# A change to a kernel

A Trainium2 kernel in Tile. Each change is traced through the code before it is run; then its result is given, and at the end why.

## The inputs

From the reference program:

~~~python
D_MODEL = 2048
BATCH = 1
SEQ = 256
DEPTH = 2
GRID_W = 64
CTX_LEN = 256
EPS = 1e-6
NA_HEADS = 16
NA_HEAD_DIM = 128
NA_WIDTH = NA_HEADS * NA_HEAD_DIM
NA_KH = 8
NA_KW = 16
SSD_HEAD_DIM = 64
SSD_WIDTH = D_MODEL
SSD_HEADS = SSD_WIDTH // SSD_HEAD_DIM
SSD_GROUPS = 8
SSD_HPG = SSD_HEADS // SSD_GROUPS
SSD_STATE = 128
SSD_CONV = 5
SSD_CHUNK = 128
SSD_XBC = SSD_WIDTH + 2 * SSD_GROUPS * SSD_STATE
SC_WIDTH = D_MODEL
SC_CONV = 3
MIX_WIDTH = NA_WIDTH + SSD_WIDTH
COL_Q = 0
COL_GATE_A = COL_Q + NA_WIDTH
COL_Z = COL_GATE_A + NA_WIDTH
COL_K = COL_Z + SSD_WIDTH
COL_V = COL_K + NA_WIDTH
COL_XBC = COL_V + NA_WIDTH
COL_DT = COL_XBC + SSD_XBC
EVEN_IN = COL_DT + 2 * SSD_HEADS
ODD_IN = 4 * SC_WIDTH
N_EVEN = (DEPTH + 1) // 2
N_ODD = DEPTH // 2
kernel_name = 'hybrid_natten_ssd_shortconv_dit'
_drawn_inputs = setup_inputs
def setup_inputs(seed: int = 0) -> dict:
    key = jax.random.key(seed)
    ks = jax.random.split(key, 21)
    nrm = jax.random.normal
    dt0 = jnp.exp(jax.random.uniform(ks[11], (N_EVEN, 2, SSD_HEADS), minval=float(np.log(1e-3)), maxval=float(np.log(1e-1))))
    return {
        'x': nrm(ks[0], (BATCH, SEQ, D_MODEL), jnp.float32),
        'c': nrm(ks[1], (BATCH, D_MODEL), jnp.float32),
        'ctx': nrm(ks[2], (BATCH, CTX_LEN, D_MODEL), jnp.float32),
        'c_ctx': nrm(ks[3], (D_MODEL,), jnp.float32),
        'ada_w': nrm(ks[4], (DEPTH, D_MODEL, 3 * D_MODEL), jnp.float32) * (0.5 * D_MODEL ** -0.5),
        'ada_b': nrm(ks[5], (DEPTH, 3 * D_MODEL), jnp.float32) * 0.02,
        'norm_g': 1.0 + 0.05 * nrm(ks[6], (DEPTH, D_MODEL), jnp.float32),
        'na_ssd_w_in': nrm(ks[7], (N_EVEN, D_MODEL, EVEN_IN), jnp.float32) * D_MODEL ** -0.5,
        'ssd_conv_w': nrm(ks[8], (N_EVEN, SSD_CONV, SSD_XBC), jnp.float32) * SSD_CONV ** -0.5,
        'ssd_conv_b': nrm(ks[9], (N_EVEN, SSD_XBC), jnp.float32) * 0.02,
        'ssd_a_log': jnp.log(jax.random.uniform(ks[10], (N_EVEN, 2, SSD_HEADS), minval=1.0, maxval=16.0)),
        'ssd_dt_bias': dt0 + jnp.log(-jnp.expm1(-dt0)),
        'ssd_d': 1.0 + 0.1 * nrm(ks[12], (N_EVEN, SSD_HEADS), jnp.float32),
        'ssd_norm_g': 1.0 + 0.05 * nrm(ks[13], (N_EVEN, SSD_WIDTH), jnp.float32),
        'q_norm_g': 1.0 + 0.05 * nrm(ks[14], (N_EVEN, NA_HEAD_DIM), jnp.float32),
        'k_norm_g': 1.0 + 0.05 * nrm(ks[15], (N_EVEN, NA_HEAD_DIM), jnp.float32),
        'na_rpb': nrm(ks[16], (N_EVEN, NA_HEADS, 2 * NA_KH - 1, 2 * NA_KW - 1), jnp.float32) * 0.1,
        'na_ssd_w_out': nrm(ks[17], (N_EVEN, MIX_WIDTH, D_MODEL), jnp.float32) * MIX_WIDTH ** -0.5,
        'sc_w_in': nrm(ks[18], (N_ODD, D_MODEL, ODD_IN), jnp.float32) * D_MODEL ** -0.5,
        'sc_conv_w': nrm(ks[19], (N_ODD, SC_CONV, SC_WIDTH), jnp.float32) * SC_CONV ** -0.5,
        'sc_w_out': nrm(ks[20], (N_ODD, SC_WIDTH, D_MODEL), jnp.float32) * SC_WIDTH ** -0.5,
    }
def setup_inputs(seed=0):
    import zlib
    import numpy as np
    out = dict(_drawn_inputs(seed))
    spreads = {}
    factors = {'ctx': 3.036,
     'ssd_conv_b': 8.0,
     'ssd_d': 7.602,
     'ssd_norm_g': 4.706,
     'q_norm_g': 8.0,
     'k_norm_g': 8.0,
     'na_rpb': 64.0}
    for name, (base, spread) in spreads.items():
        noise = np.random.default_rng([zlib.crc32(name.encode()), seed]).standard_normal(out[name].shape)
        drawn = base * np.exp(spread * noise) if base else spread * noise
        out[name] = jnp.asarray(drawn.astype(out[name].dtype))
    for name, factor in factors.items():
        out[name] = (out[name] * factor).astype(out[name].dtype)
    return out
~~~

## The kernel

This version passes the check below. Parts that the changes do not touch are left out, as marked.

~~~python
from collections import defaultdict, deque
from contextlib import ExitStack
import concourse.bass as bass
import concourse.tile as tile
from concourse import mybir
from concourse._compat import with_exitstack
F32 = mybir.dt.float32
F32R = mybir.dt.float32r
AF = mybir.ActivationFunctionType
ALU = mybir.AluOpType
AX = mybir.AxisListType
D = 2048
# ... lines 13 to 29 left out
class Plan:
# ... lines 31 to 47 left out
    def ready(self, aps):
        return max((self.w[k] for a in aps for k in self.keys(a)), default=0.0)
# ... lines 50 to 55 left out
    def cost(self, e, op, i, ins, outs):
        n = max(self.size(a) for a in ins + outs)
        if e == "PE":
            n, cols = self.size(outs[0]), outs[0].ap[0][1]
# ... lines 60 to 120 left out
def kernel_body(ctx: ExitStack, tc, x, cx, ada0, w0, adaT, w_in, w_out, sc_in, sc_out, rpb, small, const,
# ... lines 122 to 128 left out
    V, S, G, T, DMA = nc.vector, nc.scalar, nc.gpsimd, nc.tensor, nc.sync
    DMA2 = nc.scalar
    plan = Plan()
    E = plan.add
    def st(shape, tag, dt=F32, name=None):
        return sb.tile(list(shape), dt, tag=tag, name=name or tag, bufs=1)
    def drt(shape, name):
        return dr.tile(list(shape), F32, name="dram_" + name)
    GEM = (range(0, 16), range(16, 48), range(48, 64))
    NTMP, NHALF, NRAW, NW = 9, 8, 5, 3
    free_t = [st([128, 512], f"tmp{k}") for k in range(NTMP)]
    free_h = [st([128, 256], f"half{k}") for k in range(NHALF)]
    free_b = [pj.tile([128, 512], F32, tag=f"bank{k}", name=f"bank{k}", bufs=1) for k in range(8)]
# ... lines 142 to 161 left out
    two = lambda ap: ap.rearrange("p (a b) -> p a b", a=2)
    four = lambda ap: ap.rearrange("p (a b) -> p a b", a=4)
    def mm(o, l, r, start, stop):
        E(T.matmul(o, l, r, start=start, stop=stop, skip_group_check=True))
# ... lines 166 to 291 left out
    def give(pool, *bs):
        pool.extend(bs)
    W_ = lambda eng, *aps, nb=0: (eng, aps, nb)
    when = lambda f: ("if", f, 0)
# ... lines 296 to 300 left out
    C_ = lambda n: cs_[:, _coff[n][0]:_coff[n][1]]
    ident, strip, mask, mid, mhalf = C_("ident"), C_("strip"), C_("mask"), C_("mid"), C_("mhalf")
# ... lines 303 to 305 left out
    RAW, HL = {}, {}
# ... lines 307 to 311 left out
    def issue():
        while (loads or later) and (free_r or (loads and callable(loads[0]))):
# ... lines 314 to 316 left out
            if later and (not loads or (ngem[0] < loads[0][7] and len(RAW) - ngem[0] >= 5 - loads[0][7])):
                kind, key, w, r0, nb, c0, n = later.popleft()
                ngem[0] += 1
            elif loads:
                kind, key, w, r0, nb, c0, n, _ = loads.popleft()
# ... lines 322 to 363 left out
        E(V.tensor_tensor(out=Lo, in0=v, in1=H.bitcast(F32), op=ALU.subtract))
# ... lines 365 to 420 left out
    def q_proj(w, c0, nc_, rows=D):
        room[0] = 2 if w is w_in and c0 >= COL_K else 1
        nb = 1024 // nc_
        for r0 in range(0, rows, nb * 128):
# ... lines 425 to 442 left out
    E(V.scalar_tensor_tensor(out=cth, in0=cth, scalar=1.0, in1=sm[:, 0:32], op0=ALU.add, op1=ALU.mult))
    csil = st([128, 32], "csil")
    E(V.tensor_scalar(out=csil, in0=cth, scalar1=0.5, scalar2=None, op0=ALU.mult))
# ... lines 446 to 482 left out
    for r0 in (0, 1024):
# ... lines 484 to 502 left out
        E(V.tensor_scalar(out=o, in0=s, scalar1=1.0 / n, scalar2=eps, op0=ALU.mult, op1=ALU.add))
        E(G.tensor_tensor(out=o, in0=o, in1=mhalf[:, :w], op=ALU.pow))
    XS = {}
    ssq = st([128, 16], "ssq")
    def x_load(t):
        src = x if t < 2 else cx
        r0 = (t % 2) * 128
# ... lines 510 to 517 left out
    E(V.tensor_scalar(out=bs1, in0=P_("ab0")[:, 16:32], scalar1=1.0, scalar2=None, op0=ALU.add))
# ... lines 519 to 533 left out
        E(V.tensor_reduce(out=rx[:, t:t + 1], in_=ssq[:, 4 * t:4 * t + 4], axis=AX.X, op=ALU.add))
# ... lines 535 to 544 left out
        ps = bank()
# ... lines 546 to 573 left out
    def mm_ws(ps, actH, actL, H, Lo, n, first, last):
        for b in range(H.shape[-1] // 128):
# ... lines 576 to 581 left out
            mm(o, H[:, bb], actL[:, :n], False, False)
            mm(o, Lo[:, bb], actH[:, :n], False, last)
            if n == 512 or b % 2:
                pump()
    def chunk(kb0, kind, ps, first, last, lhs=None):
# ... lines 587 to 598 left out
    def proj(nc_, kind, ps, nxt, leave=False):
# ... lines 600 to 611 left out
    def ada_gen():
        bc = lambda ap: ap.unsqueeze(2).to_broadcast([128, 2, 2])
        for j in range(8):
            k2 = slice(2 * j, 2 * j + 2)
            for part, dst in ((0, A0), (1, S0)):
                if part and j in DOTS:
                    yield when(lambda: ("S", j) in got)
                    continue
                ps = None
                for q in range(4):
                    key = ("ada", j, part, q)
                    w_ = 2 if j == 0 else 4
                    if q % w_ == 0:
                        ks = [("ada", j, part, q + i) for i in range(w_)]
                        yield when(lambda: all(k in RAW for k in ks))
                        yield W_("PE", *[RAW[k][1] for k in ks], nb=0 if ps is not None else 1)
                    if ps is None:
                        ps = bank()
                    raw, v = RAW.pop(key)
                    for g in range(4):
                        mm(ps[32 * g:32 * g + 32, :256], cpad[:, 4 * q + g, :], v[:, g, :], q == 0, q == 3)
# ... lines 633 to 637 left out
                yield W_("PE", Rt)
# ... lines 639 to 643 left out
                E(V.tensor_reduce(out=p2, in_=ps[:, 256:].rearrange("p (b g c) -> p b c g", b=2, c=32)[:, :, 0:2, :],
                                  axis=AX.X, op=ALU.add))
# ... lines 646 to 651 left out
            for ts in ((0, 1), (2,), (3,)) if j == 0 else ((0, 1, 2, 3),):
                yield when(lambda: all(("xm", t, j) in got for t in ts))
                spans = [(k, slice(max(256 * k, 128 * ts[0]), min(256 * k + 256, 128 * ts[-1] + 128)))
                         for k in range(2) if {2 * k, 2 * k + 1} & set(ts)]
                o = slice(128 * ts[0], 128 * ts[-1] + 128)
                for kb in (2 * j, 2 * j + 1):
                    if j:
                        yield when(lambda: need[0] >= j or plan.t["DVE"] <= plan.t["PE"] + 600)
# ... lines 660 to 679 left out
                    give(free_t, hf)
# ... lines 681 to 693 left out
    def part_gen(j, key, t, o, p):
        yield when(lambda: j == 0 or ("part", j - 1, key, t) in got)
# ... lines 696 to 702 left out
    mrow, crow = drt([2, D], "mrow"), drt([2, D], "crow")
# ... lines 704 to 708 left out
    def rows_out(col, dst, n=16):
        yield W_("PE", col, nb=1)
        ps = bank()
# ... lines 712 to 716 left out
        E(DMA2.dma_start(dst, rowt[:n, :]))
    in_rows = lambda r: r.rearrange("(b c) -> b c", c=128)
    def dot_gen():
        yield when(lambda: "crow" in got and all(("xm", t, 7) in got for t in (2, 3)) and need[0] >= 2)
        full = []
        for c in range(2):
            yield W_("SP", crow)
            full.append(st([128, D], ("KT", "KL")[c], name=f"full{c}"))
            E(DMA.dma_start(full[c], crow[c].partition_broadcast(128)))
        part_ = statk.rearrange("p (b c h) -> p b c h", b=4, c=2)
        for j in DOTS:
            for q in range(4):
                yield when(lambda: ("dot", j, q) in RAW)
                raw = RAW["dot", j, q][0]
                yield when(lambda: need[0] >= j or plan.ready([raw]) + 2000 <= plan.t["DVE"])
# ... lines 732 to 736 left out
                RAW.pop(("dot", j, q))
                give_raw(raw)
                issue()
            k2 = slice(2 * j, 2 * j + 2)
            yield W_("DVE", statk)
            S_ = S0[:, k2, :]
# ... lines 743 to 748 stand in the diff
        yield when(lambda: ("S", DOTS[-1]) in got)
        for q, blocks in enumerate(GEM):
            for h in range(2):
# ... lines 752 to 761 stand in the diff
                    issue()
            yield W_("DVE", gp)
            p2 = lambda lo, n: (gp[:, 0, lo:lo + n], gp[:, 1, lo:lo + n])
            if q == 1:
                a, b = p2(16, 32)
                o = M1.rearrange("p r b -> p (r b)")
# ... lines 768 to 782 left out
    def rows_(j, key, t, ps, HLo, first, last):
        for k in range(2):
            kb = 2 * j + k
            tt = slice(t * 128, (t + 1) * 128)
            mm(ps, hH[kb][:, tt], HLo[0][:, k], first and k == 0, False)
            mm(ps, hL[kb][:, tt], HLo[0][:, k], False, False)
            mm(ps, hH[kb][:, tt], HLo[1][:, k], False, last and k == 1)
# ... lines 790 to 792 left out
        ps, = banks(1)
# ... lines 794 to 800 left out
    for j in range(8):
        need[0] = j
        if j == 1:
            plan.RATE = 360.0
        force(lambda: ("h", j, 0 if j == 0 else 3) in got, (urgent,) if j == 0 else (urgent, side))
        if j == 0:
# ... lines 807 to 809 left out
            for k in range(2):
                for i, (a_, w_) in enumerate(((hH, 0), (hL, 0), (hH, 1))):
                    for t in range(2):
                        mm(psk[t], a_[k][:, t * 128:(t + 1) * 128], w3[0][w_][:, k], k == 0 and i == 0, k == 1 and i == 2)
# ... lines 814 to 843 left out
    plan.RATE = Plan.RATE
    KT, KL = st([128, 4, 512], "KT", F32R), st([128, 4, 512], "KL", F32R)
    cwh = st([128, 160], "cwh")
    E(V.tensor_scalar(out=cwh, in0=P_("cw"), scalar1=0.5, scalar2=None, op0=ALU.mult))
    cbh = st([128, 32], "cbh")
    E(V.tensor_scalar(out=cbh, in0=P_("cb"), scalar1=0.5, scalar2=None, op0=ALU.mult))
    st([128, 48], "scwh")
    gqk = st([128, 1], "gqk")
# ... lines 852 to 858 stand in the diff
    def put_mix(i, o):
        if free_rows[0] > i % 16:
            yield W_("ACT", o)
            hl = st([128, 2, 256], f"hH{i}" if i < 16 else f"hL{i - 16}", F32R, name=f"mix{i}")
            E(S.copy(hl[:, 0], o))
            yield W_("DVE", hl[:, 0])
            E(V.tensor_tensor(out=hl[:, 1], in0=o, in1=hl[:, 0].bitcast(F32), op=ALU.subtract))
            mH[i] = hl
# ... lines 867 to 869 left out
        E(DMA2.dma_start(mixd[i], o))
# ... lines 871 to 874 left out
    def turn_v(t):
        for r in range(2):
            yield W_("SP", Vt[:, t, :])
            E(DMA.dma_start(vd.rearrange("(c r) n -> c r n", r=4)[:, 2 * t + r, :], Vt[64 * r:64 * r + 64, t, :]))
    def turned_v(a):
        yield W_("SP", vd)
        E(DMA.dma_start(Vt[:, 0:2, :], vd.rearrange("(t p) n -> p t n", p=128)))
# ... lines 882 to 886 left out
    def kq_gen(key, a, ps, nt, stat, dst, low, banked):
        for t in range(nt):
# ... lines 889 to 893 left out
            give(free_t, jk)
# ... lines 895 to 906 left out
        yield when(lambda: not (attn[0] < 8 * (a if key else 0)))
        for hp in (0, 2):
            yield W_("PE", kns[0], kns[1], nb=1)
# ... lines 910 to 915 left out
            hh = slice(hp, hp + 2)
            if key == "K":
                if hp:
                    give(free_t, kns[0], kns[1])
                i = pt.rearrange("p (h k c) -> p h k c", h=2, k=2)
                dh_, dl_ = (x_[:, hh, :].rearrange("p h (k c) -> p h k c", k=4)[:, :, 0::3, :] for x_ in (dst, low))
                E(S.copy(dh_, i))
                yield W_("DVE", dst[:, hh, :])
                E(V.tensor_tensor(out=dl_, in0=i, in1=dh_.bitcast(F32), op=ALU.subtract))
            else:
                if hp:
                    give(free_t, kns[0], kns[1])
                i, dh_, dl_ = pt, dst[:, hh, :].rearrange("p h c -> p (h c)"), low[:, hh, :].rearrange("p h c -> p (h c)")
                E(S.mul(dh_, i, gqk))
                yield W_("DVE", dst[:, hh, :])
                E(V.scalar_tensor_tensor(out=dl_, in0=i, scalar=gqk, in1=dh_.bitcast(F32), op0=ALU.mult, op1=ALU.subtract))
            give(free_b, pt)
        for t in range(2, nt):
            yield W_("PE", kns[t], nb=1)
# ... lines 935 to 937 left out
            o = slice(t * 128 - 128, t * 128)
            yield W_("ACT", pt)
            give(free_t, kns[t])
# ... lines 941 to 945 left out
    def v_gen(a, ps):
        yield when(lambda: not (attn[0] < 8 * a))
# ... lines 948 to 956 left out
    def silu2_gen(key, a, ps, dst, ok):
        yield when(lambda: ok())
        for b in range(2):
# ... lines 960 to 965 left out
            give(free_t, th)
            give(free_b, ps[b])
        got.add((key, a))
    BLOCKS = ((1, 2, slice(0, 256)), (2, 3, slice(0, 256)), (0, 0, slice(0, 160)), (3, 1, slice(96, 256)))
    PHL, VHL = [], [st([128, 4, 128], f"V{k}", F32R) for k in "HL"]
    s4s = [st([128, 8], f"s4_{k}") for k in range(4)]
    def head_gen(a, h):
        hd = 4 * a + h
# ... lines 974 to 984 stand in the diff
        sps = {}
        span = lambda qt: slice(96 * qt, 96 * qt + 416)
        def score(qt):
            ps = bank()
            o = slice(qt * 128, (qt + 1) * 128)
            k_ = span(qt)
            mm(ps[:, :416], QT[:, h, o], KT[:, h, k_], True, False)
            mm(ps[:, :416], QT[:, h, o], KL[:, h, k_], False, False)
            mm(ps[:, :416], QL[:, h, o], KT[:, h, k_], False, True)
            return ps
        def top(qt, ps):
# ... lines 996 to 1002 stand in the diff
            give(free_b, ps)
            E(V.tensor_scalar(out=s4[:, 2 + qt:3 + qt], in0=s4[:, qt:qt + 1], scalar1=-1.0, scalar2=None, op0=ALU.mult))
            yield W_("ACT", sp, s4)
            E(S.activation(sc, sc, AF.Exp, bias=s4[:, 2 + qt:3 + qt], scale=1.0, accum_out=s4[:, 4 + qt:5 + qt]))
        def scale_(qt):
            sp = sps[qt]
            E(V.reciprocal(s4[:, 6 + qt:7 + qt], s4[:, 4 + qt:5 + qt]))
            parts = ((sp[:, 0:416], sp[:, 0:416]),) if qt == 0 else ((sps[0][:, 480:512], sp[:, 96:128]),
                                                                      (sp[:, 128:512], sp[:, 128:512]))
            for o_, i_ in parts:
                E(V.tensor_scalar(out=o_, in0=i_, scalar1=s4[:, 6 + qt:7 + qt], scalar2=0.5, op0=ALU.mult, op1=ALU.mult))
        def trans(qt):
            pt = bank()
            for kt in range(3 if qt == 0 else 4):
                i_ = sps[0][:, 384:512] if qt and kt == 0 else sps[qt][:, kt * 128:(kt + 1) * 128]
                turn(pt[:, kt * 128:(kt + 1) * 128], i_)
            if qt:
                give(free_t, *[sps[k] for k in range(2)])
            return pt
        def parts_(ap, qt):
            f = ap.rearrange("p a b -> p (a b)")
            if qt == 0:
                return [(ap[:, 0:3, 0:128], slice(0, 384), 3)]
            edge = bass.AP(tensor=f.tensor, offset=f[:, 128:].offset, ap=[f.ap[0], [736, 2], [1, 32]])
            return [(ap[:, 1:4, 128:256], slice(128, 512), 3), (edge, None, 2)]
        def of(pt, sl, n):
            if sl is None:
                return bass.AP(tensor=pt.tensor, offset=pt.offset, ap=[pt.ap[0], [96, 2], [1, 32]])
            return pt[:, sl].rearrange("p (a b) -> p a b", a=n)
        yield when(lambda: ("K", a) in got and ("Q", a) in got)
        yield ("grow", 2, 0)
        yield W_("PE", KL[:, h, :], QL[:, h, :], nb=1)
# ... lines 1035 to 1037 left out
        yield W_("PE", nb=1)
# ... lines 1039 to 1045 left out
        yield when(lambda: hd < 1 or ("pv", hd - 1) in got)
# ... lines 1047 to 1050 left out
        for qt in range(2):
            yield W_("PE", sps[qt], nb=1)
            pt = trans(qt)
            yield W_("ACT", pt)
            hs_, ls_ = parts_(PH, qt), parts_(PL, qt)
            for o_, sl, n in hs_:
                E(S.copy(o_, of(pt, sl, n)))
            yield W_("DVE", *[o_ for o_, _, _ in hs_])
            for (o_, sl, n), (l_, _, _) in zip(hs_, ls_):
                E(V.tensor_tensor(out=l_, in0=of(pt, sl, n), in1=o_.bitcast(F32), op=ALU.subtract))
            give(free_b, pt)
        yield ("cap", 0, 0)
        yield when(lambda: ("V", a) in got and ("G", a) in got)
# ... lines 1064 to 1069 left out
        E(V.tensor_tensor(out=VL, in0=vh, in1=VH.bitcast(F32), op=ALU.subtract))
        yield W_("PE", PL, VL, nb=1)
        po = bank()
        for i, (kt, vt, q_) in enumerate(BLOCKS):
            mm(two(po)[:, :, q_], VH[:, vt], PHL_[:, :, kt, q_], i == 0, False)
            mm(po[:, q_], VL[:, vt], PH[:, kt, q_], False, i == 3)
        got.add(("pv", hd))
# ... lines 1077 to 1080 left out
        E(S.copy(rows4(o), cols4(po[:, 256:])))
        yield W_("DVE", o)
        E(V.tensor_tensor(out=rows4(o), in0=cols4(po[:, :256]), in1=rows4(o), op=ALU.add))
        give(free_b, po)
        E(V.tensor_tensor(out=o, in0=o, in1=gt[:, h, :], op=ALU.mult))
        attn[0] += 2
# ... lines 1087 to 1093 stand in the diff
        tt, rw = tmp(), half()
        E(DMA.dma_start(rw[:, :128], rows[0].partition_broadcast(128)))
        yield W_("ACT", ps)
        E(S.copy(tt, ps))
        give(free_b, ps)
        yield W_("PE", tt, nb=1)
# ... lines 1100 to 1110 left out
        E(V.tensor_tensor(out=v4, in0=p4[:, :, :64], in1=v4, op=ALU.add))
        give(free_b, pt)
        E(V.tensor_tensor(out=v4, in0=v4, in1=per(rw[:, :64]), op=ALU.add))
        yield W_("ACT", vm)
        E(S.activation(rw[:, 64:128], rw[:, 64:128], AF.Exp))
        E(S.activation(e, vf, AF.Abs))
        E(S.activation(e, e, AF.Exp, scale=-1.0))
        yield W_("DVE", tt)
        E(V.tensor_scalar(out=s, in0=e, scalar1=2.0, scalar2=None, op0=ALU.add))
        E(V.reciprocal(s, s))
        yield W_("DVE", tt)
        E(V.tensor_tensor(out=s, in0=s, in1=e, op=ALU.mult))
        E(V.tensor_tensor(out=s2, in0=s, in1=s, op=ALU.mult))
        E(V.tensor_scalar(out=e, in0=s2, scalar1=1.0 / 17, scalar2=None, op0=ALU.mult))
# ... lines 1125 to 1128 left out
        E(V.scalar_tensor_tensor(out=e, in0=e, scalar=1.0, in1=s, op0=ALU.add, op1=ALU.mult))
        E(V.tensor_scalar(out=vf, in0=vf, scalar1=0.0, scalar2=None, op0=ALU.max))
        E(V.scalar_tensor_tensor(out=vf, in0=e, scalar=2.0, in1=vf, op0=ALU.mult, op1=ALU.add))
        E(V.scalar_tensor_tensor(out=four(s2m), in0=v4, scalar=-1.0, in1=per(rw[:, 64:128]), op0=ALU.mult, op1=ALU.mult))
        dtm, dam, ha, hm = v4, four(s2m), s2m, vm
        E(V.tensor_copy(dtl, dtm[:, 0:2, :]))
        sS = rw
        yield W_("SP", s2m)
        E(DMA.dma_start(two(sS), strict))
        yield W_("PE", ha, sS, nb=1)
        pb = bank()
        pc = pb.rearrange("p (t c) -> p t c", t=8)
        sS2 = two(sS)
        mm(pc[:, 0:2, f], U, dam[:, 0:2, f], True, True)
        mm(pc[:, 0:2, b], L, dam[:, 0:2, b], False, True)
        for i, d_, lo in ((0, f, 0), (1, b, 1)):
            mm(pc[:, 2, d_], sS2[:, i, :], dam[:, lo, d_], False, True)
        t0 = plan.t["PE"]
        yield when(lambda: plan.t["PE"] > t0 + 2500)
        for i, d_ in ((0, f), (1, b)):
            mm(pc[:, 4:6, d_], sS2[:, i, :], dam[:, 2:4, d_], False, True)
        for d_, o, q in ((f, slice(3, 5), slice(0, 4, 3)), (b, slice(3, 6, 2), slice(1, 3))):
            mm(pc[:, o, d_], ONES, dam[:, q, d_], False, True)
        yield W_("DVE", pb)
        E(V.tensor_copy(csl, pc[:, 0:2, :]))
        E(V.tensor_scalar(out=ncs, in0=csl, scalar1=-1.0, scalar2=None, op0=ALU.mult))
# ... lines 1155 to 1158 left out
        E(V.tensor_tensor(out=wl[:, f], in0=wl[:, f], in1=dtm[:, 0, f], op=ALU.mult))
        E(V.tensor_tensor(out=wl[:, b], in0=wl[:, b], in1=dtm[:, 1, b], op=ALU.mult))
        E(V.tensor_tensor(out=wst, in0=wst, in1=dtm[:, 2:4, :], op=ALU.mult))
        give(free_h, hm, ha, sS)
        yield W_("PE", csl, nb=1)
        pr = bank()
        for t in range(2):
            turn(pr[:64, t * 128:(t + 1) * 128], csl[:, t, :])
        rw = tt
        yield W_("DVE", pr)
        E(V.tensor_copy(rw[:64, 0:256], pr[:64, :256]))
        yield W_("ACT", rw[:64, 0:256])
# ... lines 1171 to 1178 stand in the diff
        p3 = ps.rearrange("p (s t) -> p s t", s=nseg)
        yield W_("ACT", ps)
        E(S.activation(acc_, p3, AF.Identity, bias=cbh[:, ch:ch + 1], scale=cwh[:, 64 + ch:64 + ch + 1]))
        for k in (0, 1, 3, 4):
            yield W_("DVE", acc_)
            s = k - 2
# ... lines 1185 to 1192 left out
        E(V.scalar_tensor_tensor(out=o, in0=th, scalar=1.0, in1=acc_, op0=ALU.add, op1=ALU.mult))
    ssd_done = [0]
    Btm = [None]
    def make_b(s, ps):
        bts = []
        for i in range(2):
            bt, th = tmp(), tmp()
            b3, t3 = two(bt), two(th)
            yield from conv(ps[i], 16 + 2 * s + i, 2, b3, t3)
            if i == 0:
                yield when(lambda: not (ssd_done[0] < 2 * s))
# ... lines 1204 to 1206 left out
            give(free_t, th)
            bts.append(bt)
        for i in range(2):
            b3 = two(bts[i])
            yield W_("PE", bts[i], nb=1)
# ... lines 1212 to 1219 left out
            give(free_t, bts[i])
        got.add(("B", s))
    def make_c(s, ps):
        yield when(lambda: not (ssd_done[0] < 2 * s))
# ... lines 1224 to 1231 left out
    def make_x(s, gi, ps):
        xf = []
        for b in range(2):
            xt, th = tmp(), tmp()
            yield from conv(ps[b], 4 * s + 2 * gi + b, 2, two(xt), two(th))
            give(free_b, ps[b])
            conv_end(two(xt), two(th), two(xt))
            give(free_t, th)
            xf.append(xt)
        yield ("cap", 2, 0)
        yield when(lambda: ("B", s) in got and ("C", s) in got and "dt" in got and ssd_done[0] >= 2 * s)
        yield ("grow", 5, 0)
        if True:
            g = 2 * s + gi
            xw, xwl = [tmp(), tmp()], tmp()
            for b in range(2):
                i = 2 * gi + b
                yield W_("PE", xf[b], nb=1)
# ... lines 1250 to 1257 left out
                sub = lambda q: two(q)[:, :, b * 128:(b + 1) * 128].rearrange("p d (h c) -> p d h c", h=2)
# ... lines 1259 to 1265 left out
            yield W_("PE", xw[0], xw[1], nb=1)
            ph = bank()
            for t in range(2):
                mm(ph, Btm[0][:, gi, t, :], xw[t], t == 0, t == 1)
            give(free_t, *xw)
# ... lines 1271 to 1274 left out
            yield W_("PE", xwl, nb=1)
            p1 = bank()
            for d_ in range(2):
                mm(p1[:, d_ * 256:(d_ + 1) * 256], Btm[0][:, gi, 2 + d_, :], xwl[:, d_ * 256:(d_ + 1) * 256], d_ == 0, True)
            give(free_t, xwl)
            h1t = tmp()
            yield W_("DVE", p1, h0t)
            for d_ in range(2):
                E(V.tensor_tensor(out=h1t[:, d_ * 256:(d_ + 1) * 256].rearrange("p (h c) -> p h c", h=4),
                                  in0=h0t[:, d_ * 256:(d_ + 1) * 256].rearrange("p (h c) -> p h c", h=4),
                                  in1=ebc[:, d_ * 32 + 4 * g:d_ * 32 + 4 * g + 4].unsqueeze(2).to_broadcast([128, 4, 64]),
                                  op=ALU.mult))
            E(V.tensor_tensor(out=h1t, in0=p1, in1=h1t, op=ALU.add))
            give(free_b, p1)
            for b in range(2):
                i = 2 * gi + b
# ... lines 1291 to 1299 stand in the diff
                    for c in range(2):
                        hs = h0t if c == d_ else h1t
                        mm(pin[:, d_ * 256 + c * 128:d_ * 256 + (c + 1) * 128], hs[:, d_ * 256 + b * 128:d_ * 256 + (b + 1) * 128],
                           Cl[:, gi, c * 128:(c + 1) * 128], d_ == 0 and c == 0, True)
                yield W_("DVE", pin, Et)
                E(V.tensor_tensor(out=Et, in0=pin, in1=Et, op=ALU.mult))
                give(free_b, pin)
                yield W_("DVE", Et)
                E(V.scalar_tensor_tensor(out=yi[:, i, :], in0=xf[b][:, 0:256], scalar=dcol[:, 4 * s + i:4 * s + i + 1],
                                         in1=Et[:, 0:256], op0=ALU.mult, op1=ALU.add))
                E(V.tensor_tensor(out=yi[:, i, :], in0=yi[:, i, :], in1=Et[:, 256:512], op=ALU.add))
                give(free_t, Et, xf[b])
            give(free_t, h0t, h1t)
        got.add(("X", s, gi))
    def group_gen(s, gi):
        g = 2 * s + gi
        yield when(lambda: all(k in got for k in (("X", s, 0), ("X", s, 1), ("Z", s))))
        yield W_("PE", Bl, Cl, nb=1)
        pcb = bank()
        for c in range(2):
            cc = slice(c * 128, (c + 1) * 128)
            mm(pcb[:, cc], Bl[:, gi, cc], Cl[:, gi, cc], c == 0, True)
        CB = tmp()
        yield W_("DVE", pcb)
        bc = lambda ap: ap.unsqueeze(1).to_broadcast([128, 2, 128])
        for k, m in ((0, U), (1, L)):
            E(V.tensor_tensor(out=two(CB[:, k * 256:(k + 1) * 256]), in0=two(pcb[:, :256]), in1=bc(m), op=ALU.mult))
        give(free_b, pcb)
        ys, sqs, Ds, both_rows = [], [], [], []
        for b in range(2):
            yield W_("SP", csr)
# ... lines 1331 to 1338 stand in the diff
                rw = rows[hh]
                Dm, M = rw[:, 0:256], rw[:, 256:512]
                yield W_("ACT", rw)
                for c in range(2):
                    cc = slice(c * 128, (c + 1) * 128)
                    E(S.activation(M[:, cc], M[:, cc], AF.Identity, bias=ncs[:, c, 32 + h:33 + h], scale=1.0))
                yield W_("DVE", M)
                for c in range(2):
                    cc = slice(c * 128, (c + 1) * 128)
# ... lines 1348 to 1351 left out
                for c in range(2):
                    cc = slice(c * 128, (c + 1) * 128)
# ... lines 1354 to 1356 left out
                for c in range(2):
                    cc = slice(c * 128, (c + 1) * 128)
# ... lines 1359 to 1361 left out
                o = rows[0][:, hh * 256:hh * 256 + 256]
                E(V.tensor_tensor(out=o, in0=Dm, in1=M, op=ALU.mult))
                Ds.append(o)
            give(free_t, rows[1])
            if b:
                give(free_t, CB)
            both_rows.append(rows[0])
        yield W_("PE", Ds[3], nb=1)
        py = bank()
        for b in range(2):
            for c in range(2):
                for hh in range(2):
                    c0 = (2 * gi + b) * 128 + hh * 64
                    mm(py[64 * hh:64 * hh + 64, b * 256 + c * 128:b * 256 + (c + 1) * 128], xtm[:, c, c0:c0 + 64],
                       Ds[2 * b + hh][:, c * 128:(c + 1) * 128], b == 0 and c == 0, True)
        give(free_t, *both_rows)
# ... lines 1378 to 1391 left out
        E(V.tensor_tensor(out=sqs[0], in0=sqs[0], in1=sqs[1], op=ALU.add))
        give(free_h, sqs[1])
        yield ("cap", 0, 3)
        yield W_("PE", sqs[0], nb=1)
        pst = bank()
        for t in range(2):
            mm(pst[:, t:t + 1], sqs[0][:, t * 128:(t + 1) * 128], ONES[:, :1], t == 0, True)
# ... lines 1399 to 1402 left out
        E(V.tensor_scalar(out=r2, in0=pst[:, 0:2], scalar1=1.0 / 256, scalar2=4 * EPS, op0=ALU.mult, op1=ALU.add))
        give(free_b, pst)
        E(G.tensor_tensor(out=r2, in0=r2, in1=mhalf[:, :2], op=ALU.pow))
        yield W_("PE", r2, nb=1)
# ... lines 1407 to 1423 left out
    def do_g(a, nxt, leave=False):
        psG = banks(2)
        proj(512, 256, psG, nxt, leave)
        spawn(urgent, silu2_gen("G", a, psG, gt, lambda: attn[0] >= 8 * a and (a or ("K", 0) in got)), 1)
# ... lines 1428 to 1449 left out
    for k in range(2):
        W, _ = use()
        for kb in range(8 * k, 8 * k + 8):
            mm(psD, W[:, kb - 8 * k], hH[kb], kb == 0, False)
            mm(psD, W[:, kb - 8 * k], hL[kb], False, kb == KB - 1)
# ... lines 1455 to 1486 left out
    def mix_gen(ip):
        pair = (2 * ip, 2 * ip + 1)
        yield when(lambda: all(i in written or mH[i] is not None for i in pair) and free_rows[0] > (2 * ip + 1) % 16)
# ... lines 1490 to 1495 left out
        m3 = two(mx)
        E(DMA2.dma_start(m3[:, :n], mixd[i0:i0 + n].rearrange("b p c -> p b c")))
        yield W_("ACT", mx)
        for j, i in enumerate(pair):
            hl = st([128, 2, 256], f"hH{i}" if i < 16 else f"hL{i - 16}", F32R, name=f"mix{i}")
# ... lines 1501 to 1513 left out
    x1 = []
    passed = set()
    at = [0]
    def res_gen(k, c0, ps):
        cols = slice(c0, c0 + 512)
# ... lines 1519 to 1521 left out
        for t in range(2):
            yield when(lambda: at[0] >= 9 + 3 * t or k in passed)
            gb, xr = tmp(), tmp()
# ... lines 1525 to 1527 left out
        for t in range(2):
            gb, xr = g2[t]
# ... lines 1530 to 1556 left out
        E(V.scalar_tensor_tensor(out=A1, in0=M1[:, 1], scalar=1.0, in1=P_("g1"), op0=ALU.add, op1=ALU.mult))
# ... lines 1558 to 1580 left out
        E(V.tensor_reduce(out=s3, in_=ss1[:, :, 0:3], axis=AX.X, op=ALU.add))
        E(V.tensor_scalar(out=s3, in0=s3, scalar1=D * EPS, scalar2=None, op0=ALU.add))
# ... lines 1583 to 1691 left out
    for ns in ((0, 512), (1024,), (1536,)):
        pss = [banks(2) for n in ns]
        for ip in range(16):
# ... lines 1695 to 1702 left out
            if hold[0]:
# ... lines 1704 to 1709 left out
                if free_w and pos["split"] in RAW:
                    split()
                spawn(urgent, norm_gen(), 0, 1)
                for t in range(2):
                    done_ = 0
                    for q, (H, Lo) in enumerate(ws):
                        for b in range(2):
                            i = 2 * order[NTAIL + q] + b
                            tt = slice(t * 128, (t + 1) * 128)
                            for a_, w_ in ((0, H), (0, Lo), (1, H)):
                                if t and done_ == NSTOP:
                                    force(lambda: ("r", 0) in got, (urgent,))
                                mm(pss[0][t], mH[i][:, a_, tt], w_[:, b], False, NTAIL + q == 15 and b == 1 and a_ == 1)
# ... lines 1723 to 1731 left out
        if len(ns) == 2:
            force(lambda: attn[0] == 32 and not side)
            x1 += [st([128, D], "KT", name="x1a"), st([128, D], "Vt", name="x1b")]
# ... lines 1735 to 1751 left out
    ud = [drt([258, 512], f"u{i}") for i in range(4)]
# ... lines 1753 to 1755 left out
    def ordered(k, gen):
        yield when(lambda: seq[0] == k)
# ... lines 1758 to 1760 left out
        if k == 13:
            budget[0] += 4
            give(free_t, *cg, *u)
        seq[0] += 1
    def over(rows_, b):
        yield W_("PE", *rows_, nb=1)
# ... lines 1767 to 1778 left out
    def hv_gen(i, ps):
# ... lines 1780 to 1787 left out
        if i == 0:
            E(V.memset(wr[0][:2], 0.0))
            yield W_("SP", wr[0])
            for d in ud:
                z = d[0:1, :]
                E(DMA.dma_start(bass.AP(tensor=z.tensor, offset=z.offset, ap=[[257 * 512, 2], [1, 512]]), wr[0][:2]))
        yield W_("SP", *u, *wr)
        for t in range(2):
            E(DMA.dma_start(ud[i][1 + 128 * t:129 + 128 * t, :], u[t]))
        for k in range(3):
            E(DMA.dma_start(wr[k], scr[k, i * 512:(i + 1) * 512].partition_broadcast(128)))
        for t in range(2):
            yield W_("SP", *cg, ud[i])
            for k in range(2):
                E(DMA.dma_start(cg[k], ud[i][128 * t + 2 * k:128 * t + 2 * k + 128, :]))
# ... lines 1803 to 1808 left out
        give(free_t, *wr)
# ... lines 1810 to 1816 left out
    def bg_gen(i, ps):
# ... lines 1818 to 1822 left out
        for b in range(0, 4, 2):
            pt = yield from over(sg, b)
            for k in range(2):
                kb, p_ = 4 * i + b + k, pt[:, k * 256:k * 256 + 256]
                yield W_("ACT", pt)
                hl = st([128, 2, 256], f"hH{kb}", F32R, name=f"y2_{kb}")
                E(S.copy(hl[:, 0], p_))
                yield W_("DVE", hl[:, 0])
                E(V.tensor_tensor(out=hl[:, 1], in0=p_, in1=hl[:, 0].bitcast(F32), op=ALU.subtract))
                y2[kb] = hl
            give(free_b, pt)
    for i in range(4):
        for part, gen in ((1, cg_gen), (2, hv_gen), (3, gg_gen), (0, bg_gen)):
            ps = banks(2)
            kb0 = 0
            if i == 0 and part == 1:
                kb0 = 8
                ws = []
                for t in range(2):
                    for kb in range(8):
# ... lines 1843 to 1846 left out
                        tt = slice(t * 128, (t + 1) * 128)
                        for a_, w_ in ((0, H), (0, Lo), (1, H)):
                            mm(ps[t], h1[kb][a_][:, tt], w_[:, kb % 2], kb == 0 and a_ == 0 and w_ is H, False)
# ... lines 1850 to 1853 left out
                force(lambda: ("h1", kb + 1, 1) in got)
                chunk(kb, "act", ps, kb == 0, kb == KB - 2, lambda i: h1[i])
            spawn(urgent, ordered(4 * i + (1, 2, 3, 0).index(part), gen(i, ps)), 2 if i == 0 and part in (1, 2) else 0)
    def fin_gen(n, ps):
        cols = slice(n * 512, (n + 1) * 512)
        yield when(lambda: n_back[0] >= 15)
# ... lines 1860 to 1876 stand in the diff
            force(lambda: n_back[0] >= 15, (urgent, back))
        ps = banks(2)
        for kb in range(0, KB if n < 3 else KB - 6, 2):
            force(lambda: y2[kb + 1] is not None)
# ... lines 1881 to 1894 stand in the diff
def kernel(**inputs):
    import numpy as np
    import concourse.bacc as bacc
    from concourse.bass_utils import run_bass_kernel_spmd
    f = lambda n: np.asarray(inputs[n])
    chan = lambda v: np.asarray(v).reshape(-1, 128).T
    def col(v):
        o = np.zeros((128, 1), np.float32)
        o[:v.size, 0] = v.ravel()
        return o
    small = np.concatenate([
        chan(f('c')), chan(f('c_ctx')), chan(f('norm_g')[0]), chan(f('ada_b')[0]), chan(f('norm_g')[1]), chan(f('ada_b')[1]),
        chan(f('ssd_conv_w')[0]), chan(f('ssd_conv_b')[0]), chan(f('ssd_norm_g')[0]), col(f('q_norm_g')), col(f('k_norm_g')),
        chan(f('sc_conv_w')[0]), col(f('ssd_dt_bias')), col(f('ssd_a_log')),
        chan(np.repeat(f('ssd_d')[0], 64))], axis=1)
    j = np.arange(128)
    qc, kc = j // 4 + 32 * np.arange(2)[:, None], np.arange(64)
    start = np.clip(qc - 8, 0, 48)[:, :, None]
    ok = np.where((kc >= start) & (kc < start + 16), 0, -1e30).astype(np.float32)
# ... lines 1914 to 1920 stand in the diff
    const = np.concatenate([
        np.eye(128, dtype=np.float32), one((j[:, None] % 32) == np.arange(2)[None]), np.full((128, 16), -0.5, np.float32),
        ok[0, :, 32:40], ok[1, :, 24:32], le, o, le.T, ok[0, :, :32], ok[1, :, 32:]], axis=1)
    strict = np.stack([lt.T, lt], axis=1)
    ada0 = np.stack([f('ada_w')[0][q * 512:(q + 1) * 512, b + j * 256:b + j * 256 + 256].reshape(4, 128, 256).transpose(1, 0, 2)
                     for j in range(8) for b in (2048, 0) for q in range(4)]).reshape(64, 128, 1024)
    w0 = np.stack([f('na_ssd_w_in')[0][j * 256:j * 256 + 256, c:c + 512].reshape(2, 128, 512).transpose(1, 0, 2)
                   for j in range(8) for c in (COL_K, COL_V, COL_Q)]).reshape(24, 128, 1024)
    for j in (4, 5, 7):
        for q in range(4):
            k0, c0 = (q % 2) * 1024, j * 256 + (q // 2) * 128
            ada0[8 * j + 4 + q] = f('ada_w')[0][k0:k0 + 1024, c0:c0 + 128].T
    adaT = np.concatenate([f('ada_w')[0][:, 4096:], f('ada_w')[1]], axis=1).reshape(2, 1024, 64, 128).transpose(2, 0, 3, 1)
    adaT = adaT.reshape(128, 128, 1024)
    arr = {
        'x': f('x')[0], 'cx': f('ctx')[0], 'ada0': ada0, 'w0': w0, 'adaT': adaT, 'w_in': f('na_ssd_w_in')[0],
        'w_out': f('na_ssd_w_out')[0], 'sc_in': f('sc_w_in')[0], 'sc_out': f('sc_w_out')[0], 'rpb': table,
        'small': small, 'const': const, 'strict': strict,
        'rows': np.concatenate([f('ssd_dt_bias')[0].reshape(1, 64), f('ssd_a_log')[0].reshape(1, 64)], axis=1),
# ... lines 1940 to 1942 left out
    for n in _INS:
        a = np.ascontiguousarray(arr[n])
# ... lines 1945 to 1950 left out
    return r.results[0]["out_0"].reshape(1, 256, D)
~~~

## The check

Each version is built for the chip and then run in the instruction-level simulator with its race detector on. The run must end, and the outputs must be finite and agree with the reference within bounds. A version can fail by a data race, a semaphore race, a deadlock, NaN or inf, wrong values, a read of memory that it has not written, or a refusal by the build. The simulator fills memory that was never written with NaN and refuses most reads of bytes that still belong to an earlier tile. Tile gives a tile its slot at its first write; tiles of one tag take their slots in the order in which the code first writes them, while other ready work may be reordered; a deadlock over slots is found when the kernel is built.

## Change 1, to the kernel above

~~~diff
--- before.py
+++ after.py
@@ -743,6 +743,7 @@
             E(V.tensor_reduce(out=S_, in_=part_[:, 0:2], axis=AX.X, op=ALU.add))
             E(V.tensor_tensor(out=S_, in0=S_, in1=P_("ab0")[:, k2].unsqueeze(2).to_broadcast([128, 2, 2]), op=ALU.add))
             got.add(("S", j))
+    n_dot = [0]
     def gemv_gen():
         yield from rows_out(csil, crow.rearrange("r (b c) -> (r b) c", c=128), 32)
         got.add("crow")
@@ -752,10 +753,11 @@
                 yield W_("SP", crow, csb)
                 E(DMA.dma_start(csb, crow[0, h * 1024:(h + 1) * 1024].partition_broadcast(128)))
                 for m in blocks:
-                    yield when(lambda: ("gem", m, h) in RAW and plan.ready([RAW["gem", m, h][0]]) + 1500 <= plan.t["DVE"])
+                    yield when(lambda: ("gem", m, h) in RAW and (n_dot[0] < plan.t["PE"] / 9600.0 - 22 or plan.ready([RAW["gem", m, h][0]]) + 1500 <= plan.t["DVE"]))
                     yield W_("DVE", RAW["gem", m, h][0], csb)
                     raw, _ = RAW.pop(("gem", m, h))
                     ngem[0] -= 1
+                    n_dot[0] += 1
                     E(V.tensor_tensor_reduce(out=raw, in0=raw, in1=csb, scale=1.0, scalar=0.0, op0=ALU.mult, op1=ALU.add,
                                              accum_out=gp[:, h, m:m + 1]))
                     give_raw(raw)
@@ -852,7 +854,7 @@
     E(V.scalar_tensor_tensor(out=gqk, in0=P_("qg"), scalar=float(128 ** -0.5), in1=P_("kg"), op0=ALU.mult, op1=ALU.mult))
     vd = drt([256, 512], "vd")
     for b_ in bias:
-        E(G.memset(b_.rearrange("p a b -> p (a b)")[:, 128:544], 0.0))
+        E(G.memset(b_.rearrange("p a b -> p (a b)")[:, 128:608], 0.0))
     dcol = P_("dcol")
     mixd = drt([32, 128, 256], "mixd")
     mH = [None] * 32
@@ -974,11 +976,10 @@
         bt, s4 = bias[hd % 2], s4s[hd % 4]
         yield when(lambda: hd < 2 or ("pv", hd - 2) in got)
         yield W_("SP")
-        bf = bt.rearrange("p a b -> p (a b)")[:, :672]
-        for o_, c_, n_ in ((0, 0, 128), (304, 128, 64), (544, 192, 128)):
-            E(DMA.dma_start(bf[:, o_:o_ + n_], rpb[hd, :, c_:c_ + n_]))
+        bf = bt.rearrange("p a b -> p (a b)")[:, :736]
+        E(DMA.dma_start(bass.AP(tensor=bf.tensor, offset=bf.offset, ap=[bf.ap[0], [304, 3], [1, 128]]), rpb[hd]))
         yield W_("DVE", bt)
-        for o_, m_ in ((0, mask[:, 0:32]), (304, mid), (544, mask[:, 32:64])):
+        for o_, m_ in ((0, mask[:, 0:32]), (304, mid), (608, mask[:, 32:64])):
             n_ = m_.shape[-1]
             bv = bf[:, o_:o_ + 4 * n_].rearrange("p (c r) -> p c r", r=4)
             E(V.tensor_tensor(out=bv, in0=bv, in1=m_.unsqueeze(2).to_broadcast([128, n_, 4]), op=ALU.add))
@@ -996,7 +997,7 @@
             sp = sps[qt] = tmp()
             if qt == 0:
                 E(V.memset(sp[:, 416:480], 0.0))
-            b_ = bass.AP(tensor=bf.tensor, offset=bf[:, 336 * qt:].offset, ap=[bf.ap[0], [128, 2], [1, 208]])
+            b_ = bass.AP(tensor=bf.tensor, offset=bf[:, 336 * qt:].offset, ap=[bf.ap[0], [128 + 64 * qt, 2], [1, 208]])
             sc = sp[:, span(qt)]
             E(V.tensor_tensor_reduce(out=two(sc), in0=two(ps[:, :416]), in1=b_, scale=1.0,
                                      scalar=-3.0e38, op0=ALU.add, op1=ALU.max, accum_out=s4[:, qt:qt + 1]))
@@ -1087,7 +1088,7 @@
         yield from put_mix(hd, o)
     dtl, csl, wst, wl = st([128, 2, 64], "dtl"), st([128, 2, 64], "csl"), st([128, 2, 64], "wst"), st([128, 64], "wl")
     ncs, ebc = st([128, 2, 64], "ncs"), st([128, 64], "ebc")
-    csr, exr = drt([64, 256], "csr"), drt([64, 256], "exr")
+    csr, exr = drt([32, 2, 256], "csr"), drt([32, 2, 256], "exr")
     def dt_gen(ps):
         f, b = slice(0, 32), slice(32, 64)
         per = lambda ap: ap.unsqueeze(1).to_broadcast([128, 4, 64])
@@ -1171,8 +1172,10 @@
         E(S.activation(rw[:64, 256:512], pr[:64, :256], AF.Exp))
         give(free_b, pr)
         yield W_("AQ", rw)
-        E(DMA2.dma_start(csr, rw[:64, 0:256]))
-        E(DMA2.dma_start(exr, rw[:64, 256:512]))
+        for d_ in range(2):
+            E(DMA2.dma_start(csr[:, d_, :], rw[32 * d_:32 * d_ + 32, 0:256]))
+        for d_ in range(2):
+            E(DMA2.dma_start(exr[:, d_, :], rw[32 * d_:32 * d_ + 32, 256:512]))
         give(free_t, rw)
         got.add("dt")
     def conv(ps, ch, nseg, acc_, th):
@@ -1291,9 +1294,8 @@
                 yield W_("SP", exr)
                 Et = tmp()
                 for hh in range(2):
-                    e0 = exr[4 * g + 2 * b + hh, :]
-                    E(DMA.dma_start(two(Et)[64 * hh:64 * hh + 64],
-                                    bass.AP(tensor=e0.tensor, offset=e0.offset, ap=[[0, 64], [32 * 256, 2], [1, 256]])))
+                    e0 = exr[4 * g + 2 * b + hh]
+                    E(DMA.dma_start(Et[64 * hh:64 * hh + 64], e0.rearrange("d t -> (d t)").partition_broadcast(64)))
                 yield W_("PE", h1t, nb=1)
                 pin = bank()
                 for d_ in range(2):
@@ -1331,8 +1333,8 @@
             rows = []
             for hh in range(2):
                 rw = tmp()
-                r0 = csr[4 * g + 2 * b + hh, :]
-                E(DMA.dma_start(two(rw), bass.AP(tensor=r0.tensor, offset=r0.offset, ap=[[0, 128], [32 * 256, 2], [1, 256]])))
+                r0 = csr[4 * g + 2 * b + hh]
+                E(DMA.dma_start(rw, r0.rearrange("d t -> (d t)").partition_broadcast(128)))
                 rows.append(rw)
             for hh in range(2):
                 h = 4 * g + 2 * b + hh
@@ -1860,17 +1862,20 @@
         gb, o = tmp(), tmp()
         yield W_("SP", mrow[1:2])
         E(DMA.dma_start(gb, mrow[1, cols].partition_broadcast(128)))
-        for t in range(2):
-            if t:
+        for t, c0, c1 in ((0, 0, 512), (1, 0, 512)) if n < 3 else ((0, 0, 512), (1, 0, 256), (1, 256, 512)):
+            if t and not c0:
                 o = tmp()
-            yield when(lambda: n < 3 or (3, t) in at)
-            yield W_("DVE", ps[t], gb)
-            E(V.tensor_tensor(out=o, in0=ps[t], in1=gb, op=ALU.mult))
-            give(free_b, ps[t])
-            E(V.tensor_tensor(out=o, in0=o, in1=x1[t][:, cols], op=ALU.add))
-            yield W_("SP", o)
-            E(DMA.dma_start(out[t * 128:(t + 1) * 128, cols], o))
-            give(free_t, o)
+            c = slice(c0, c1)
+            yield when(lambda: n < 3 or (3, t, c1) in at)
+            yield W_("DVE", ps[t][:, c], gb)
+            E(V.tensor_tensor(out=o[:, c], in0=ps[t][:, c], in1=gb[:, c], op=ALU.mult))
+            if c1 == 512:
+                give(free_b, ps[t])
+            E(V.tensor_tensor(out=o[:, c], in0=o[:, c], in1=x1[t][:, n * 512 + c0:n * 512 + c1], op=ALU.add))
+            yield W_("SP", o[:, c])
+            E(DMA.dma_start(out[t * 128:(t + 1) * 128, n * 512 + c0:n * 512 + c1], o[:, c]))
+            if c1 == 512:
+                give(free_t, o)
         give(free_t, gb)
     for n in range(4):
         if n == 1:
@@ -1881,14 +1886,14 @@
             chunk(kb, "act", ps, kb == 0, kb == KB - 2, lambda i: (y2[i][:, 0], y2[i][:, 1]))
         spawn(urgent, fin_gen(n, ps), 3)
     ws = [use(q) for q in range(3)]
-    for t in range(2):
+    for t, c0, c1 in ((0, 0, 512), (1, 0, 256), (1, 256, 512)):
         for q, (H, Lo) in enumerate(ws):
             for b in range(2):
                 hl = y2[KB - 6 + 2 * q + b]
                 for a_, w_ in ((0, H), (0, Lo), (1, H)):
-                    mm(ps[t], hl[:, a_, t * 128:(t + 1) * 128], w_[:, b], False, q == 2 and b == 1 and a_ == 1)
+                    mm(ps[t][:, c0:c1], hl[:, a_, t * 128:(t + 1) * 128], w_[:, b, c0:c1], False, q == 2 and b == 1 and a_ == 1)
                 pump()
-        at.append((3, t))
+        at.append((3, t, c1))
         pump()
     force(lambda: not urgent, (urgent,))
 _INS = ['x', 'cx', 'ada0', 'w0', 'adaT', 'w_in', 'w_out', 'sc_in', 'sc_out', 'rpb', 'small', 'const', 'strict', 'rows', 'scr']
@@ -1914,7 +1919,8 @@
     kr, qr = np.arange(4), j % 4
     pick = lambda q, cols: f('na_rpb')[0][:, (kr - qr[:, None] + 7)[:, None, :],
                                           (np.clip(cols - qc[q][:, None], -15, 15) + 15)[:, :, None]].reshape(16, 128, -1)
-    table = np.concatenate([pick(0, kc[:32]), pick(0, kc[32:40]), pick(1, kc[24:32]), pick(1, kc[32:])], axis=2)
+    table = np.concatenate([pick(0, kc[:32]), pick(0, kc[32:40]), pick(1, kc[24:32]), np.zeros((16, 128, 64), np.float32),
+                            pick(1, kc[32:])], axis=2).reshape(16, 128, 3, 128)
     one = lambda m: m.astype(np.float32)
     le, lt = one(j[:, None] <= j[None]), one(j[:, None] < j[None])
     o = np.ones((128, 128), np.float32)
~~~

### Trace

1. Hunks in diff order.
- `n_dot = [0]` and a relaxed `when` in `gemv_gen`, plus a count per product; touches raw load tiles, `csb`, `gp`.
- Bias memset widened from `128:544` to `128:608`.
- `head_gen`: view of 736 instead of 672, one DMA of three 128-wide runs at step 304, third mask at 608.
- `top`: segment step `128 + 64 * qt`.
- `csr`, `exr`: DRAM shape [64, 256] becomes [32, 2, 256]; four ACT-queue writes replace two.
- `make_x` and `group_gen`: reads become a flattened row broadcast.
- `fin_gen`: for n = 3, row tile 1 goes in two column halves.
- Last matmul loop: same halves, tags `(3, t, c1)`.
- Host table: 64 zero columns inserted, reshaped to (16, 128, 3, 128).

2. Gemv gate. The new condition is `("gem", m, h) in RAW and (n_dot[0] < plan.t["PE"] / 9600.0 - 22 or ...)`. First trip: n_dot is 0, so the new arm opens once the planned PE time exceeds 22 × 9600 = 211200. A middle trip with n_dot = 20 needs 403200; the last, 127, needs 1430400. Before that the old arm still applies. Can the product be issued before its load? Presence in `RAW` is still required, and the next line, `yield W_("DVE", RAW["gem", m, h][0], csb)`, keeps its place. If the DMA has been issued but has not landed, Tile makes the DVE instruction wait on the tile's write. Could that wait form a cycle? An arm joined by `or` only lets the product be issued earlier, `give_raw(raw)` then frees the buffer earlier, and the load it waits on stands before it in the code. The lines of `issue` are partly left out, but the printed test on `ngem[0]` is fed by the same decrement as before. `n_dot` is a list in the enclosing function, defined before the generator runs. No failure here.

3. Host table. Widths along axis 2: 32×4 = 128, 8×4 = 32, 8×4 = 32, zeros 64, 32×4 = 128, total 384 = 3 × 128. Chunk 0 is the first pick, chunk 1 is 32 + 32 + 64 zeros, chunk 2 the last pick. `rpb[hd]` is then [128, 3, 128]. The declaration of inputs lies in lines left out; the printed `a = np.ascontiguousarray(arr[n])` runs over `_INS`, and nothing printed fixes a second shape for `rpb`.

4. Bias tile coverage. Writes: memset 128..608; DMA 0..128, 304..432, 608..736. Together 0..736 with no hole, so is every read backed?
 - qt = 0: offset 0, step 128: 0..208 and 128..336. Order of values: 128 bias, 80 zeros, 176 zeros (128..304), 32 bias (304..336). That is 128 + 256 + 32 = 416.
 - qt = 1: offset 336, step 192: 336..544 and 528..736. Values: 32 bias (336..368), 64 zeros from the table (368..432), 112 memset zeros (432..544); then 80 zeros (528..608) and 128 bias (608..736). Again 32 + 256 + 128 = 416.
 
 With the old step 128 the second run was 464..672; the new start 528 is 64 higher, as is 608 against 544. The two shifts agree.

5. Masks. `mid` has 8 + 8 = 16 columns, so the add covers 304..368 and leaves the 64 zeros alone. The third covers 608..736. The zeros at 368..432 are rewritten with zeros for every head, so no bias accumulates there. The DMA rewrites 304..368 before each add, so masks do not accumulate either.

6. Legality and order of that DMA. The SBUF pattern is `[bf.ap[0], [304, 3], [1, 128]]`: partitions come from dim 0, and later steps are 304 elements within a row. The Trainium skill's SBUF page warns that a later step of a whole row, or a run past the end of the row, goes into neighbouring bytes. The last element is 304×2 + 127 = 735. Is the row that long? The allocation of `bias` is left out; the former code already cut the flat view with `[:, :672]`, which suggests a longer row without proving it. This stays open as unseen. Against the memset and against the reads for head hd − 2, Tile orders the accesses by overlap.

7. `csr` and `exr`. After the transposes, row r of `rw` is direction r // 32, head r % 32, since `f` is 0..32 and `b` is 32..64. Writes: d = 0 puts rows 0..32 into `csr[:, 0, :]`, d = 1 rows 32..64 into `csr[:, 1, :]`; `exr` likewise from columns 256..512. The old read for head h took flat h×256 and (h + 32)×256. The new one takes `csr[h]`, [2, 256], flattened to 512: forward first, backward second. For h = 0 and h = 31 (flat 15872..16384 of 16384) this stays inside.

8. Destination shapes: `rw` is [128, 512] against a 128-fold broadcast; `Et[64 * hh:64 * hh + 64]` is [64, 512] against a 64-fold one. The halves that `two` gave are 0..256 and 256..512, so the contents match. Does the read wait for both writes? The Trainium skill's DMA page says DMAs are not ordered by queue, only by the completion semaphore. `csr[h]` overlaps both writers of the DRAM tile, and Tile places a wait on each. A single-writer assumption appears nowhere in the printed lines.

9. Final matmuls. Tags appended: (3, 0, 512), (3, 1, 256), (3, 1, 512). `fin_gen` for n = 3 asks for the same three; for n < 3 the condition is true at once. `ps[1][:, 0:256]` gets 18 matmuls with `w_[:, b, 0:256]`, then 256..512 gets 18. Start flags are False throughout; the full-width chunk at kb = 0 cleared and set the bits for all 512 columns, so both halves accumulate onto the earlier ten blocks. Each half closes with its own stop.

10. Bank collision. After the first half, `pump()` may emit the DVE product reading `ps[1][:, 0:256]`, and PE then writes columns 256..512 of the same bank. The PSUM page says disjoint columns of one bank and quadrant still collide. Does anything order them? Both accesses are to one PSUM tile, and Tile serializes any pair of two engines on the same bank of a tensor. If the product is emitted among the second half's matmuls, the later ones wait for it; if after, it waits for them. Time is lost, values are not: the first half is complete, and the hardware permits a synchronised read inside an open group.

11. `fin_gen` buffers. For n = 3: t = 0 uses the first `o`; (1, 0, 256) takes a new `tmp()`; (1, 256, 512) keeps it since `not c0` is false. Bank and tile are returned only where c1 == 512. Residual and output columns are 1536..1792 and 1792..2048. Every column is written once; the second half's product touches other columns than the first half's store. The names c0, c1 set in the main loop come at the end of issue, while `fin_gen` has locals.

12. Weighing. Layout, table, masks and strides move together; the DRAM rows keep their values; the tags match. The riskiest new access is the DVE read of half a bank that PE is still filling, closed by Tile's same-bank ordering within one tile. What remains is the unseen length of the bias row and the unseen input declaration. The forecast is that the version passes.

Verdict before the run: it passes the check (chance of passing: 88 in 100).

### Result

The version passed the check. It also gave the right result on a Trainium2 chip.

## Why change 1 passed

A near version read memory that it had not written, or went out of bounds:

~~~text
RuntimeError: Attempt to read data for sbuf tensor bias0_158 (id: 69) accessed memory that's partially uninitialized
~~~

From that version to this one:

~~~diff
--- before.py
+++ after.py
@@ -855,5 +855,5 @@
     vd = drt([256, 512], "vd")
     for b_ in bias:
-        E(G.memset(b_.rearrange("p a b -> p (a b)")[:, 128:544], 0.0))
+        E(G.memset(b_.rearrange("p a b -> p (a b)")[:, 128:608], 0.0))
     dcol = P_("dcol")
     mixd = drt([32, 128, 256], "mixd")
~~~

The place closest to breaking is the bias row, which the change lays out anew. For `qt` = 1, `top` now reads two runs of 208 from offset 336 with step `128 + 64 * qt` = 192: 336..544 and 528..736. The DMA writes 0..128, 304..432 and 608..736, so 544..608 depends wholly on the memset. `[:, 128:608]` fills that gap, and every read byte has a writer.

The near version kept `[:, 128:544]`. There, 64 columns, 544..608, have no printed writer, while the second run crosses them. Its message, a read of `bias0_158` that is "partially uninitialized", names the tile but not the instruction. The first reader to touch those columns is likely the `tensor_tensor_reduce` for `qt` = 1, since the printed mask adds cover only 0..128, 304..368 and 608..736.

In the kernel before the change the same `128:544` was enough because the third block was loaded at 544, directly behind the memset, and read only to 672. Moving that block to 608 removed this cover.

The rule here, that every column of this strided read must have been written, comes from the check's description and the message. The chip run with the right result is reported for the full version only; no chip run of the near version is reported.

The trace in hindsight. Step 4 decided it: the union of memset and DMA, 0..736, against both read patterns, each 416 wide. Its sums recount correctly. Step 12 named the half-bank PSUM read as the riskiest access, while the near run shows the bias gap to be a place that breaks; step 4 had already closed it. Step 6 rested on the unprinted allocation of `bias`, step 3 on the unprinted declaration of `rpb`, and step 2 partly on left-out lines of `issue`. The pass shows that the table's shape is accepted and is evidence, without the allocation being printed, that the row holds 736 elements; the correct chip result agrees.

To carry over. When a block inside a partly memset tile is moved and a read stride is changed with it, list all writes as intervals and check each run of the strided read against their union, including gaps that the moved block used to border.
